# A change to a kernel

A Trainium2 kernel in raw Bass. Each change is traced through the code before it is run; then its result is given, and at the end why.

## The inputs

From the reference program:

~~~python
D_MODEL = 1024
BATCH = 1
SEQ = 2048
DEPTH = 2
DEC_BATCH = 1
DEC_SEQ = 64
PAST_LEN = 1024
CHUNK = 64
N_MIXERS = 2
E_A = D_MODEL
CONV_W = 31
CONV_STATE = CONV_W - 1
E_B = 2 * D_MODEL
H_B = 8
DH_B = E_B // H_B
SGU_CHUNK = 128
EPS = 1e-6
N_A = (DEPTH + 1) // 2
N_B = DEPTH // 2
kernel_name = "chunk_causal_conformer_gmlp_hybrid_step"
_drawn_inputs = setup_inputs
def setup_inputs(seed: int = 0) -> dict:
    key = jax.random.key(seed)
    ks = jax.random.split(key, 20)
    f32 = jnp.float32
    n = jax.random.normal
    return {
        "x_prompt": n(ks[0], (BATCH, SEQ, D_MODEL), f32),
        "x_sample": n(ks[1], (DEC_BATCH, DEC_SEQ, D_MODEL), f32),
        "state_conv": n(ks[2], (N_A, DEC_BATCH, CONV_STATE, E_A), f32) * 0.5,
        "pre_norm_g": 1.0 + 0.02 * n(ks[3], (DEPTH, D_MODEL), f32),
        "post_norm_g": 1.0 + 0.02 * n(ks[4], (DEPTH, D_MODEL), f32),
        "a_w_in": n(ks[5], (N_A, D_MODEL, 3 * E_A), f32) * D_MODEL ** -0.5,
        "a_conv_w": n(ks[6], (N_A, CONV_W, E_A), f32) * CONV_W ** -0.5,
        "a_conv_b": 0.02 * n(ks[7], (N_A, E_A), f32),
        "a_ln_g": 1.0 + 0.02 * n(ks[8], (N_A, E_A), f32),
        "a_ln_b": 0.02 * n(ks[9], (N_A, E_A), f32),
        "a_w_out": n(ks[10], (N_A, E_A, D_MODEL), f32) * E_A ** -0.5,
        "b_w_in": n(ks[11], (N_B, D_MODEL, 3 * E_B), f32) * D_MODEL ** -0.5,
        "b_ln_g": 1.0 + 0.02 * n(ks[12], (N_B, E_B), f32),
        "b_ln_b": 0.02 * n(ks[13], (N_B, E_B), f32),
        "b_w_s": n(ks[14], (N_B, H_B, SGU_CHUNK, SGU_CHUNK), f32) * SGU_CHUNK ** -0.5,
        "b_s_bias": 1.0 + 0.02 * n(ks[15], (N_B, H_B, SGU_CHUNK), f32),
        "b_w_out": n(ks[16], (N_B, E_B, D_MODEL), f32) * E_B ** -0.5,
    }
def setup_inputs(seed=0):
    import zlib
    import numpy as np
    out = dict(_drawn_inputs(seed))
    spreads = {}
    factors = {'post_norm_g': 2.692,
     'a_ln_g': 2.868,
     'a_ln_b': 3.126,
     'b_ln_g': 2.904,
     'b_ln_b': 2.776,
     'b_s_bias': 6.014}
    for name, (base, spread) in spreads.items():
        noise = np.random.default_rng([zlib.crc32(name.encode()), seed]).standard_normal(out[name].shape)
        drawn = base * np.exp(spread * noise) if base else spread * noise
        out[name] = __import__('jax').numpy.asarray(drawn.astype(out[name].dtype))
    for name, factor in factors.items():
        out[name] = (out[name] * factor).astype(out[name].dtype)
    return out
~~~

## The kernel

This version passes the check below. Parts that the changes do not touch are left out, as marked.

~~~python
from contextlib import ExitStack
import concourse.bass as bass
from concourse import mybir
P = 128
D = 1024
EA = 1024
EB = 2048
N_PROMPT, N_SAMPLE = 2048, 64
NT = N_PROMPT + N_SAMPLE
TAPS = 31
EVEN, ODD = 16, 15
HIST = TAPS - 1
GROUPS = 8
KD = D // P
KB = EB // P
JA = EA // P
NTILES = 17
PADDED = HIST + N_PROMPT + HIST + N_SAMPLE
EPS = 1e-6
ORG = (0, 1024)
WIDTH = (1024, 1088)
TILES = (range(0, 8), range(8, 17))
CHUNKS = (((0, 512), (512, 512)), ((0, 364), (364, 364), (728, 360)))
NCH = (2, 3)
UNITS_A = 3 * JA
CONV_W = (1024, 1024 + HIST + N_SAMPLE)
NBLK = 2 * JA
AT_EVEN, AT_ODD = 1, 1 + EVEN
AT_Y0 = AT_ODD + ODD
AT_OVER, AT_BOTH = AT_Y0 + 1, AT_Y0 + 2
STEPS = AT_BOTH + EVEN
VW = 512
NQ = EB // VW
TH = tuple(w // 2 for w in WIDTH)
NG = (1, 2)
GW = tuple(t // n for t, n in zip(TH, NG))
SUBS = tuple(KB * n for n in NG)
KH = KD // 2
LEFT = {"M1": "A11", "M2": "A12", "M3": "S4", "M4": "A22", "M5": "S1", "M6": "S2", "M7": "S3"}
RIGHT = {"M1": "B11", "M2": "B21", "M3": "B22", "M4": "T4", "M5": "T1", "M6": "T2", "M7": "T3"}
SLOTS = ("T3", "B11", "T2", "T1", "B21")
# ... lines 42 to 57 stand in the diff
        steps[key] = (k, hi)
        for b in range(NBLK):
            if k <= STEPS * b + AT_Y0 - 1 < hi:
                read.setdefault(key, []).append(b)
            if k <= STEPS * b + STEPS - 1 < hi:
                ends.setdefault(key, []).append(b)
        k = hi
    assert k == NBLK * STEPS
    return steps, read, ends
def build(nc, x, wa_in, wa_out, wb_v, wb_uz, wb_out, hist, conv_w, chan_par, pre_g, post_g, b_gb, ws_t, s_bias,
          consts, y_out, conv_out, v_out):
    fp32 = mybir.dt.float32
    f32r = mybir.dt.float32r
    ALU = mybir.AluOpType
    ACT = mybir.ActivationFunctionType
    c_d = nc.dram_tensor("c_scratch", [JA, P, PADDED], fp32).ap()
    y_d = nc.dram_tensor("y_scratch", [NTILES, P, KD, P], fp32).ap()
    zs_d = nc.dram_tensor("silu_z_scratch", [NTILES, P, KD, P], fp32).ap()
    x1_d = nc.dram_tensor("x1_scratch", [NT, D], fp32).ap()
    v_d = nc.dram_tensor("v_scratch", [NT, EB], fp32).ap()
    s_d = nc.dram_tensor("s_scratch", [NTILES, P, KB, P], fp32).ap()
    ctx = ExitStack()
    with ctx:
        base = (nc.sbuf_base + 31) // 32 * 32
        top = nc.sbuf_usable_end // 32 * 32
# ... lines 83 to 217 left out
        for h, (b22, t4, b22_raw, t4_raw) in enumerate(((r1_at + 49152, r1_at + 53248, r1_at + 59392, m_at + 17920),
                                                        (r1_at + 46080, r1_at + 58880, r1_at + 30464, c_at + 17408))):
            QBh.append({n: at(o, f"{n}h{h}", [P, KH * P], f32r) for n, o in (("B22", b22), ("T4", t4))})
            QBl.append({n: at(o + 2048, f"{n}l{h}", [P, KH * P], f32r) for n, o in (("B22", b22), ("T4", t4))})
            B22r.append([at(w_at + 22528, f"B22r{h}0", [P, KH * P]), at(b22_raw, f"B22r{h}1", [P, KH * P])])
            T4r.append(at(t4_raw, f"T4r{h}", [P, KH * P]))
        def q_raw_of(h, b, j):
            if b in SLOTS:
                return QWr[:, SLOTS.index(b), 1, :]
            return {"B12": B12r, "B22": B22r[h][j % 2], "T4": T4r[h]}[b][:, :]
        QAh, QAl = [], []
        for h, sums in enumerate(((("S1", r1_at, r1_at + 8192), ("S2", r1_at + 32768, r1_at + 40960),
# ... lines 230 to 233 left out
            for i in range(2):
                for k in range(2):
                    part = (slice(None), slice(k * KH, (k + 1) * KH), slice(i * TH[h], (i + 1) * TH[h]))
                    hi[f"A{i + 1}{k + 1}"], lo[f"A{i + 1}{k + 1}"] = HBh[h][part], HBl[h][part]
# ... lines 238 to 240 left out
            hi["S4"], lo["S4"] = hi["A21"], lo["A21"]
# ... lines 242 to 244 left out
        SR = [{"S1": [(all_k, at(r1_at + 8192, "S1r0", [P, KH, TH[0]])[:, :, :])],
               "S2": [(all_k, at(r1_at + 40960, "S2r0", [P, KH, TH[0]])[:, :, :])],
               "S3": [(all_k, at(e_at, "S3r0", [P, KH, TH[0]])[:, :, :])],
               "S4": [(all_k, at(r2_at + KD * WIDTH[0] * 4, "S4r0", [P, KD, WIDTH[0]])[:, 0:KH, TH[0]:])]},
              {"S1": [(all_k, at(r1_at, "S1r1", [P, KH, TH[1]])[:, :, :])],
# ... lines 250 to 252 left out
               "S4": [(all_k, at(c_at + 8704, "S4r1", [P, KH, TH[1]])[:, :, :])]}]
# ... lines 254 to 317 left out
        def unit_a(n):
            return n // UNITS_A, n % UNITS_A // 3, n % 3
        a_pos, a_free, count = {}, [], {"sig": 0, "prod": 0, "zs": 0}
        a_order = [(n, c) for c in range(2) for n in range(3)]
        a_order += [(n, c) for n in range(3, 2 * UNITS_A) for c in range(NCH[n // UNITS_A])]
# ... lines 323 to 327 left out
        def a_end(n):
            return a_pos[n, NCH[n // UNITS_A] - 1] + 1
# ... lines 330 to 360 left out
        def q_split(h, b, j):
            i = SPLITS.index(b) if b in SPLITS else 0 if SLOTS.index(b) < 2 else 1
            return len(SPLITS) * (KB * h + j) + i + 1
        def q_summed(h, b, j):
            return len(SUMS) * (KB * h + j) + SUMS.index(b) + 1
        def q_arrived(h, b, j):
            return (u_raw + [q_raw])[("B11", "B21", "B12", "B22").index(b)], 16 * (KB * h + j + 1)
# ... lines 368 to 383 left out
        ADDED = [[("S1a", 0), ("S1b", 0), ("S1c", 0), ("S2a", 0), ("S2b", 0)]
                 + [(f"S3{c}", i) for c in "abc" for i in range(len(SR[h]["S3"]))]
                 + [(f"S4{c}", 0) for c in "abc"] for h in range(2)]
        SPLIT = [[("S2", 0), ("S1", 0), ("S3", 0), ("S4", 0)],
                 [("S2", 0), ("S3", 0), ("S3", 1), ("S1", 0), ("S4", 0)]]
# ... lines 389 to 430 left out
        def _(sp):
# ... lines 432 to 435 left out
            def a_load(n):
                if n >= 3:
                    sp.wait_ge(a_mm, a_end(n - 3))
                sp.dma_start(kp(raw[n % 3]), wa_in[n % UNITS_A, :, :]).then_inc(a_raw[n % 3], 16)
# ... lines 440 to 449 left out
            def c_loads(key):
                for b in conv_read.get(key, []):
                    if b + 1 < NBLK:
                        c_load(b + 1)
            def wo_load(h, k):
                if k == 0 and h == 0:
                    sp.wait_ge(a_mm, a_end(UNITS_A - 1))
# ... lines 457 to 469 left out
            def o_load_z(t):
# ... lines 471 to 473 left out
                if t == 1:
                    sp.wait_ge(a_mm, a_end(2 * UNITS_A - 1))
# ... lines 476 to 486 left out
            def o_loads(h):
# ... lines 488 to 490 left out
                if h == 0:
                    sp.wait_ge(a_mm, a_end(2 * UNITS_A - 1))
# ... lines 493 to 515 left out
            def q_load(h, b, j):
                if j > 0:
                    if b == "B12":
                        sp.wait_ge(q_sum, q_summed(h, "T3", j - 1))
# ... lines 520 to 523 left out
                if b == "B22" and j > 1:
                    sp.wait_ge(u_lo, q_split(h, "B22", j - 2))
                if b == "B22" and j == 1:
# ... lines 527 to 532 left out
            def v_stage(h):
# ... lines 534 to 539 left out
                for b in ("B12", "B22", "B11", "B21"):
# ... lines 541 to 544 left out
                for q in range(NQ):
                    if 2 <= q + 1 < NQ:
                        v_load(h, q + 1)
                    for i in range(n):
                        if h == 0 and i < 8:
                            c_loads(("V", q, i))
# ... lines 551 to 566 left out
            def wb_load(h, i):
                k, last = K_ORDER[h][i], SUBS[h] - 1
                if h == 0 and k == 0:
                    sp.wait_ge(u_mm, q_mm(h, "M5", last))
                if h == 0 and k == 4:
                    sp.wait_ge(u_mm, q_mm(h, "M4", last))
                    sp.wait_ge(q_add, q_added(h, "C21", last))
                if h == 1 and k == 5:
                    sp.wait_ge(u_mm, q_mm(h, "M7", last))
                if h == 1 and k == 0:
                    sp.wait_ge(u_mm, q_mm(h, "M5", last))
                if h == 1 and k == 3:
                    sp.wait_ge(u_mm, q_mm(h, "M3", last))
                if h == 1 and k == 6:
                    sp.wait_ge(u_mm, q_mm(h, "M4", last))
                    sp.wait_ge(u_mu, q_gated(h, 1, KB - 1))
                sp.dma_start(rawb[k // 8][:, k % 8, :], wb_out[k * P:(k + 1) * P, :]).then_inc(w_raw[k], 16)
            def s_load(t, part=1):
                h, i = half_of(t), t - TILES[half_of(t)][0]
                ks, done = slice(0, KB), b_lds[t % 2]
                if i == 0 and part == 0:
                    ks = slice(0, EARLY)
                    sp.wait_ge(u_sst, 16 * KB * h + 16 * (h + 1) * EARLY)
                    sp.wait_ge(u_mm, q_mm(h, "M7", SUBS[h] - 1))
                if i == 0 and part == 1:
                    ks, done = slice(EARLY, KB), b_ldp
                    sp.wait_ge(u_sst, u_stored(h))
                if i == 1:
                    sp.wait_ge(u_mev, KB * (h + 1))
                    if h == 1:
                        sp.wait_ge(u_vst, 16 * KB)
                if i >= 2:
                    sp.wait_ge(o_main, bi(t) - 1)
                sp.dma_start(st7[t % 2][:, ks, 0:rows(t)], s_d[t, :, ks, 0:rows(t)]).then_inc(done, 16)
            def b_load_x(t):
                if t >= 2:
                    sp.wait_ge(b_st[t % 2], 16 * (t // 2))
                sp.dma_start(x7[t % 2][0:rows(t), :], rows_of(x1_d, t)).then_inc(n1_ld[t % 2], 16)
            def q_stage(h):
                vt_load(h, 0)
                if h == 0:
                    sp.wait_ge(q_slo, s_split(h, "S3"))
                    sbb_load(h)
                for j in range(KB):
                    if j + 1 < KB:
                        for b in ("B12", "B22", "B11", "B21"):
                            q_load(h, b, j + 1)
                        vt_load(h, j + 1)
                    if h == 0:
                        for part in range(3):
                            c_loads(("U", j, part))
# ... lines 618 to 639 stand in the diff
                        o_load_y(10)
                if h == 0:
                    for k in range(KD):
                        wo_load(1, k)
            x_load(0)
            sp.dma_start(con[:, :], consts).then_inc(ld_con, 16)
            sp.dma_start(gpre[:, :], pre_g[0:1, :].to_broadcast([P, D])).then_inc(n1_g, 16)
            for t in range(1, 4):
                x_load(t)
            a_load(0)
            x_load(4)
            a_load(1)
            x_load(5)
            a_load(2)
            for t in range(6, 8):
                x_load(t)
            sp.dma_start(par[:, :], chan_par).then_inc(ld_par, 16)
            sp.dma_start(c_d[:, :, HIST + N_PROMPT:2 * HIST + N_PROMPT], hist).then_inc(ld_hist, 16)
            for t in range(8, 11):
                x_load(t)
            sp.wait_ge(n1_sc, 6)
            sp.dma_start(cw[:, :, :], conv_w).then_inc(ld_cw, 16)
            for n in range(2 * UNITS_A):
                if n + 3 < 2 * UNITS_A:
# ... lines 664 to 669 left out
                c_loads(("A", n))
# ... lines 671 to 686 left out
        def _(pool):
# ... lines 688 to 695 left out
            def c_store(b):
                h, j = b // JA, b % JA
                pool.wait_ge(a_prod, a_count(UNITS_A * h + 3 * j + 1, NCH[h] - 1))
# ... lines 699 to 702 left out
            def z_store(b):
                h, j = b // JA, b % JA
                pool.wait_ge(a_zs, a_count(UNITS_A * h + 3 * j + 2, NCH[h] - 1))
# ... lines 706 to 709 left out
            def y_stores(key):
                for b in conv_ends.get(key, []):
                    h, j = b // JA, b % JA
                    pool.wait_ge(a_conv, b + 1)
                    full, tail = tiled(y_d, h, j)
                    nc.gpsimd.dma_start(full, yc[:, 0:1024].rearrange("p (t n) -> p t n", n=P)).then_inc(a_yst, 16)
                    if h == 1:
                        nc.gpsimd.dma_start(tail, yc[:, 1024 + HIST:CONV_W[1]]).then_inc(a_yst, 16)
# ... lines 718 to 733 left out
            def v_stage(h):
                first, n = TILES[h][0], len(TILES[h])
                for q in range(NQ):
                    for i in range(n):
                        u, t = v_index(h, q, i), first + i
                        pool.wait_ge(v_gel, u + 1)
                        nc.gpsimd.dma_start(v_d[t * P:t * P + rows(t), q * VW:(q + 1) * VW], vb[u % 5][0:rows(t), :])\
                            .then_inc(v_st[u % 5], 16)
                        if h == 0:
                            y_stores(("V", q, i))
                pool.wait_ge(v_agg, first + n)
                s = slice(first, first + n)
                nc.gpsimd.tensor_scalar(vmv[:, s, 1], vmv[:, s, 1], EPS, None, ALU.add).then_inc(v_eps, 1)
                pool.wait_ge(v_eps, h + 1)
                nc.gpsimd.tensor_tensor(vrs[:, s], vmv[:, s, 1], half_neg[:, 0:n], ALU.pow).then_inc(v_rs, 1)
            def s_store(h, j):
                pool.wait_ge(u_mz, KB * h + j + 1)
                full, tail = tiled(s_d, h, j)
                nc.gpsimd.dma_start(full, m6[:, 0:1024].rearrange("p (t n) -> p t n", n=P)).then_inc(u_sst, 16)
                if h == 1:
                    nc.gpsimd.dma_start(tail, m6[:, 1024:1088]).then_inc(u_sst, 16)
            def u_stage(h):
                for j in range(KB):
                    if j >= 1:
                        s_store(h, j - 1)
                    if h == 1:
                        pool.wait_ge(u_vo, j + 1)
                        nc.gpsimd.dma_start(v_out[:, j * P:(j + 1) * P], vo[:, :]).then_inc(u_vst, 16)
                    if h == 0:
                        for part in range(3):
# ... lines 764 to 769 stand in the diff
                    pool.wait_ge(o_post, bi(t) + 1)
                    nc.gpsimd.dma_start(rows_of(y_out, t), x7[t % 2][0:rows(t), :]).then_inc(b_st[t % 2], 16)
                    if h == 0:
                        y_stores(("B", i))
                        if i in (5, 6):
                            ln_rsqrt(i + 3)
            nc.gpsimd.memset(half_neg[:, :], -0.5).then_inc(c_neg, 1)
            pool.wait_ge(c_neg, 1)
            for t in range(9):
                n1_rsqrt(t)
            for n in range(2 * UNITS_A):
                h, j, m = unit_a(n)
                for i in (2 * n, 2 * n + 1):
                    if 9 + i < NTILES:
                        n1_rsqrt(9 + i)
                if m == 1:
                    c_store(JA * h + j)
                if m == 2:
                    z_store(JA * h + j)
                y_stores(("A", n))
                if n in (44, 45):
                    ln_rsqrt(n - 44)
            pool.wait_ge(a_cst, c_stored(NBLK - 1))
            nc.gpsimd.dma_start(conv_out[:, :, 0, :], c_d[:, :, N_PROMPT:N_PROMPT + HIST].rearrange("j p n -> p j n"))\
# ... lines 794 to 811 left out
        def _(act):
# ... lines 813 to 828 left out
            def a_chunk(n, c):
# ... lines 830 to 842 left out
                if c == (1 if n < 3 else 0):
                    if 3 <= n + 2 < 2 * UNITS_A:
# ... lines 845 to 903 left out
            def v_stage(h):
# ... lines 905 to 915 left out
                for q in range(NQ):
                    for i in range(n):
                        if q + 1 < NQ and i < KD:
                            v_high(h, q + 1, i)
                        if q + 1 == NQ and i == 2:
                            q_high(h, SPLITS[0], 0)
                            q_high(h, SPLITS[1], 0)
                        if q + 1 == NQ and i == (5, 3)[h]:
                            s_high(h, "S2")
                        if h == 0 and q + 1 == NQ and i == 6:
                            s_high(h, "S1")
# ... lines 927 to 941 left out
            def q_high(h, b, j):
                if b == SPLITS[0]:
                    act.wait_ge(q_sum, q_summed(h, "T3", j))
                    act.wait_ge(*q_arrived(h, "B11", j))
                elif b == SPLITS[1]:
                    act.wait_ge(q_sum, q_summed(h, "T1", j))
                    act.wait_ge(*q_arrived(h, "B21", j))
                elif b == "B22":
                    act.wait_ge(*q_arrived(h, b, j))
                else:
                    act.wait_ge(q_sum, q_summed(h, b, j))
                if b in SPLITS[0:2]:
                    out, raw = QW[:, b, 0, :], QWr[:, b, 1, :]
                else:
                    out, raw = QBh[h][b][:, :], q_raw_of(h, b, j)
                    if j > 0:
                        act.wait_ge(u_mm, q_mm(h, {"B22": "M3", "T4": "M4"}[b], q_last(h, j - 1)))
                    else:
                        act.wait_ge(v_mm, V_DONE[h])
                        if h == 1:
                            act.wait_ge(q_slo, s_split(h, "S3"))
                nc.scalar.activation(out, raw, ACT.Copy).then_inc(u_hi, 1)
            def s_high(h, n):
                if (h, n) not in ((0, "S2"), (1, "S2"), (0, "S1")):
                    act.wait_ge(v_mm, V_DONE[h])
                step = {"S1": "S2b", "S2": "S2b", "S3": "S3c", "S4": "S4c"}[n]
                act.wait_ge(q_s, s_added(h, step, len(SR[h][n]) - 1))
                for ks, raw in SR[h][n]:
                    nc.scalar.activation(QAh[h][n][:, ks, :], raw, ACT.Copy).then_inc(q_shi, 1)
# ... lines 971 to 984 left out
            def copy_m7(h, sub):
                act.wait_ge(u_mm, q_mm(h, "M7", sub))
                if sub >= 2:
                    act.wait_ge(q_add, q_added(h, "C21", sub - 2))
                nc.scalar.activation(m7[h][sub % 2][:, :], PS[:, 4, 0:GW[h]], ACT.Copy).then_inc(q_copy, 1)
            def gelu_11(h, sub):
                j = sub // NG[h]
                act.wait_ge(u_mm, q_mm(h, "M2", sub))
                if j > 0:
                    act.wait_ge(u_mu, q_gated(h, 0, j - 1))
                if sub == 0:
                    act.wait_ge(v_mm, V_DONE[h])
                nc.scalar.activation(gu[h][:, q_cols(h, 0, sub)], PS[:, 0, 0:GW[h]], ACT.Gelu).then_inc(u_gel, 1)
            def gelu_21(h, sub):
                act.wait_ge(q_add, q_added(h, "C21", sub))
                c = gu[h][:, q_cols(h, 1, sub)]
                nc.scalar.activation(c, c, ACT.Gelu).then_inc(u_gel, 1)
            def silu_22(h, sub):
                act.wait_ge(q_add, q_added(h, "C22", sub))
                c = sz[:, q_cols(h, 1, sub)]
                nc.scalar.activation(c, c, ACT.Silu).then_inc(u_silu, 1)
            def silu_12(h, sub):
                j = sub // NG[h]
                act.wait_ge(u_mm, q_mm(h, "M3", sub))
                if j > 0:
                    act.wait_ge(u_mz, KB * h + j)
                if sub == 0:
                    act.wait_ge(v_bn, V_DONE[h])
                    for s, v in enumerate(v_stored(h)):
                        act.wait_ge(v_st[s], v)
                nc.scalar.activation(sz[:, q_cols(h, 0, sub)], PS[:, 3, 0:GW[h]], ACT.Silu).then_inc(u_silu, 1)
            def q_stage(h):
                last = SUBS[h] - 1
                s_high(h, "S3")
                copy_ab(h, 0)
# ... lines 1020 to 1034 stand in the diff
                    if first:
                        q_high(h, SPLITS[1], j)
                    copy_ab(h, sub)
                    copy_m7(h, sub)
                    if h == 0:
                        v_norm(j)
                    silu_12(h, sub - 1)
                    if first:
                        q_high(h, "B22", j)
                        q_high(h, "T4", j)
# ... lines 1045 to 1054 stand in the diff
                b_high(h, 0)
# ... lines 1056 to 1061 stand in the diff
                act.wait_ge(*wb_arrived(h, k))
                nc.scalar.activation(Wbh[k // 8][:, k % 8, :], rawb[k // 8][:, k % 8, :], ACT.Copy).then_inc(b_hi, 1)
            def t_high(t, part=1):
                h, i = half_of(t), t - TILES[half_of(t)][0]
                ks = slice(0, KB)
                if i == 0 and part == 0:
                    ks = slice(0, EARLY)
                    act.wait_ge(u_mm, q_mm(h, "M5", SUBS[h] - 1))
                if i == 0 and part == 1:
                    ks = slice(EARLY, KB)
                    act.wait_ge(b_ldp, 16 * (h + 1))
                else:
                    act.wait_ge(b_lds[t % 2], 16 * (t // 2 + 1))
                if i >= 2:
                    act.wait_ge(o_main, bi(t) - 1)
                n = rows(t)
                nc.scalar.activation(s7h[t % 2][:, ks, 0:n], st7[t % 2][:, ks, 0:n], ACT.Copy).then_inc(b_sh, 1)
            def b_square(t):
                act.wait_ge(o_main, bi(t) + 1)
                if t > TILES[half_of(t)][0]:
                    act.wait_ge(o_sq, bi(t))
                if t > TILES[half_of(t)][0] + 1:
                    act.wait_ge(o_r2, bi(t) - 1)
                n, s = rows(t), t % 2
                b = b_pair(t)
# ... lines 1087 to 1096 stand in the diff
                    b_square(t)
                    if i + 2 < n:
                        t_high(t + 2)
                    if h == 0 and i == 5:
                        o_silu(8)
                    if h == 0 and i == 6:
                        for k in range(KD):
                            wo_high(1, k)
                            if k == 1:
                                o_high(8)
                            if k == 3:
                                o_silu(9)
            n1_square(0)
            n1_square(1)
            for t in range(8):
                n1_high(t)
                if t in (1, 3, 5):
                    a_high(t // 2)
                if t + 2 < 9:
                    n1_square(t + 2)
            for n, c in a_order:
                a_chunk(n, c)
                if c < NCH[1] - 1:
                    continue
# ... lines 1121 to 1136 left out
        def _(dve):
# ... lines 1138 to 1197 left out
            def fill(key):
                conv_steps(*steps_at.get(key, (0, 0)))
            def a_chunk(n, c):
# ... lines 1201 to 1203 left out
                k0, k1 = steps_at.get(("A", n), (0, 0))
                conv_steps(k0 + (k1 - k0) * c // NCH[h], k0 + (k1 - k0) * (c + 1) // NCH[h])
                if c == (1 if n < 3 else 0):
                    if 3 <= n + 2 < 2 * UNITS_A:
# ... lines 1208 to 1304 left out
            def v_stage(h):
# ... lines 1306 to 1317 left out
                for q in range(NQ):
                    for i in range(n):
# ... lines 1320 to 1326 left out
                        if h == 0 and i < 8:
                            fill(("V", q, i))
# ... lines 1329 to 1371 left out
            def u_mixed(h, j):
                dve.wait_ge(u_add, KB * h + j + 1)
                if j >= 1:
                    dve.wait_ge(u_sst, 16 * j if h == 0 else 16 * KB + 32 * j)
                b, g1 = MIX, par[:, P_BG + j:P_BG + j + 1]
                dve.wait_ge(u_mix, KB * h + j + 1)
                if h == 1:
                    nc.vector.scalar_tensor_tensor(out=m6[:, 1024:1088], in0=PS[:, 5, 0:N_SAMPLE], scalar=g1,
                                                   in1=addj[:, 0:N_SAMPLE], op0=ALU.mult, op1=ALU.add)
                nc.vector.scalar_tensor_tensor(
                    out=m6[:, 0:1024].rearrange("p (a n) -> p a n", n=P),
                    in0=banks(b).rearrange("p (a n) -> p a n", n=P), scalar=g1,
                    in1=addj[:, :].unsqueeze(1).to_broadcast([P, 8, P]), op0=ALU.mult, op1=ALU.add).then_inc(u_mev, 1)
            def q_add_up(h, b, j):
                if b == "T3":
                    dve.wait_ge(*q_arrived(h, "B22", j))
                    dve.wait_ge(*q_arrived(h, "B12", j))
                    if j > 0:
                        dve.wait_ge(u_mm, q_mm(h, "M7", q_last(h, j - 1)))
                    one_in, two_in, op = "B22", "B12", ALU.subtract
                if b == "T2":
                    dve.wait_ge(*q_arrived(h, "B11", j))
                    dve.wait_ge(q_sum, q_summed(h, "T3", j))
                    if j > 0:
                        dve.wait_ge(u_mm, q_mm(h, "M6", q_last(h, j - 1)))
                    one_in, two_in, op = "T3", "B11", ALU.add
                if b == "T1":
                    dve.wait_ge(q_sum, q_summed(h, "T2", j))
                    if j > 0:
                        dve.wait_ge(u_mm, q_mm(h, "M5", q_last(h, j - 1)))
                    one_in, two_in, op = "B22", "T2", ALU.subtract
                if b == "T4":
                    dve.wait_ge(*q_arrived(h, "B21", j))
                    if j > 0:
                        dve.wait_ge(u_lo, q_split(h, "T4", j - 1))
                    one_in, two_in, op = "B21", "T2", ALU.subtract
                nc.vector.tensor_tensor(q_raw_of(h, b, j), q_raw_of(h, one_in, j), q_raw_of(h, two_in, j), op)\
                    .then_inc(q_sum, 1)
            def q_low(h, b, j):
                dve.wait_ge(q_sum, q_summed(h, "T2" if b == SPLITS[0] else "T4", j))
                dve.wait_ge(u_hi, q_split(h, b, j))
                if b in SPLITS[0:2]:
                    out, raw, hi = QW[:, b, 1, :], QWr[:, b, 1, :], QW[:, b, 0, :]
                else:
                    out, raw, hi = QBl[h][b][:, :], q_raw_of(h, b, j), QBh[h][b][:, :]
                split_low(out, raw, hi, u_lo)
            def s_add(h, step):
                n = step[0:2]
                first = {"S1a": ("A21h", "A22h", ALU.add), "S2a": ("S1", "A11h", ALU.subtract),
                         "S3a": ("A11h", "A21h", ALU.subtract), "S4a": ("A12h", "S2h", ALU.subtract)}
                more = {"S1b": ("A21l", ALU.add), "S1c": ("A22l", ALU.add), "S2b": ("A11l", ALU.subtract),
                        "S3b": ("A11l", ALU.add), "S3c": ("A21l", ALU.subtract), "S4b": ("A12l", ALU.add),
                        "S4c": ("S2l", ALU.subtract)}
                def part(name, ks):
                    if name == "S1":
                        return SR[h]["S1"][0][1]
                    return (QAh if name[-1] == "h" else QAl)[h][name[0:-1]][:, ks, :].bitcast(fp32)
                for i, (ks, raw) in enumerate(SR[h][n]):
                    if step == "S1a":
                        dve.wait_ge(v_mm, v_index(h, NQ - 1, 0))
                    if step == "S2a":
                        dve.wait_ge(q_s, s_added(h, "S1c"))
                    if step == "S4a":
                        dve.wait_ge(q_shi, s_split(h, "S2"))
                        if h == 0:
                            dve.wait_ge(v_mm, V_DONE[h])
                            dve.wait_ge(q_s, s_added(h, "S3c"))
                    if step == "S4c":
                        dve.wait_ge(q_slo, s_split(h, "S2"))
                    if step in first:
                        one_in, two_in, op = first[step]
                        one, two = part(one_in, ks), part(two_in, ks)
                    else:
                        two_in, op = more[step]
                        dve.wait_ge(q_s, s_added(h, f"{n}{chr(ord(step[2]) - 1)}", i))
                        one, two = raw, part(two_in, ks)
                    nc.vector.tensor_tensor(raw, one, two, op).then_inc(q_s, 1)
# ... lines 1449 to 1452 left out
            def q_ahead(h, i):
                if i == 0:
                    q_add_up(h, "T3", 0)
                    s_add(h, "S1a")
                if h == 1 and i == 0:
                    s_add(h, "S1b")
                if i == 1:
                    q_add_up(h, "T2", 0)
                    q_add_up(h, "T1", 0)
                    s_add(h, "S1c" if h else "S1b")
                if h == 1 and i == 1:
                    s_add(h, "S2a")
                if i == 2:
                    q_add_up(h, "T4", 0)
                    s_add(h, "S2b" if h else "S1c")
                if h == 1 and i == 2:
                    s_add(h, "S3a")
                if i == 3:
                    q_low(h, SPLITS[0], 0)
                    q_low(h, SPLITS[1], 0)
                if h == 0:
                    if i == 3:
                        s_add(h, "S2a")
                    if i == 4:
                        s_add(h, "S2b")
                    if i == 5:
                        s_add(h, "S3a")
                        s_low(h, "S2")
                    if i == 6:
                        s_add(h, "S3b")
                        s_low(h, "S1")
                    if i == 7:
                        s_add(h, "S3c")
                else:
                    if i == 4:
                        s_low(h, "S2")
                        s_add(h, "S3b")
                    if i == 5:
                        s_add(h, "S3c")
                        s_add(h, "S4a")
                    if i == 6:
                        s_add(h, "S4b")
                        s_add(h, "S4c")
# ... lines 1496 to 1504 left out
                    .then_inc(q_add, 1)
            def add_21(h, sub):
                j = sub // NG[h]
                dve.wait_ge(u_mm, q_mm(h, "M4", sub))
                if j > 0:
                    dve.wait_ge(u_mu, q_gated(h, 1, j - 1))
                nc.vector.tensor_tensor(gu[h][:, q_cols(h, 1, sub)], PS[:, 1 + sub % 2, 0:GW[h]], m7[h][sub % 2][:, :],
                                        ALU.add).then_inc(q_add, 1)
            def q_gate_u(h, part, j):
                c = slice(part * TH[h], (part + 1) * TH[h])
                dve.wait_ge(u_gel, q_gel(h, ("C11", "C21")[part], q_last(h, j)))
                dve.wait_ge(u_mev, KB * h + j + 1)
                nc.vector.tensor_tensor(m6[:, c], m6[:, c], gu[h][:, c], ALU.mult).then_inc(u_mu, 1)
            def q_gate_z(h, j):
                dve.wait_ge(u_silu, q_silu(h, "C12", q_last(h, j)))
                dve.wait_ge(u_mu, q_gated(h, 1, j))
                c = slice(0, WIDTH[h])
                nc.vector.tensor_tensor(m6[:, c], m6[:, c], sz[:, c], ALU.mult).then_inc(u_mz, 1)
            def q_stage(h):
                first, last = TILES[h][0], SUBS[h] - 1
                s_low(h, "S3")
                if h == 0:
                    dve.wait_ge(v_rs, 1)
                    nc.vector.scalar_tensor_tensor(out=vneg[:, :], in0=vmv[:, 0:8, 0], scalar=-1.0, in1=vrs[:, 0:8],
# ... lines 1529 to 1538 stand in the diff
                for j in range(KB):
                    if j > 0:
                        p = q_last(h, j - 1)
                        if h == 1:
                            u_mixed(h, j - 1)
                        add_22(h, p)
                        q_add_up(h, "T1", j)
                        q_add_up(h, "T4", j)
                        if h == 0:
                            u_mixed(h, j - 1)
# ... lines 1549 to 1555 stand in the diff
                        add_21(h, p)
                        q_low(h, "B22", j)
# ... lines 1558 to 1564 stand in the diff
                        q_gate_u(h, 1, j - 1)
                        q_gate_z(h, j - 1)
                    fill(("U", j, 2) if h == 0 else None)
                    if h == 1:
                        add_22(h, 2 * j)
                        v_norm(j)
                        u_add_bias(h, j)
                        if j + 1 < KB:
                            q_add_up(h, "T3", j + 1)
                        add_21(h, 2 * j)
# ... lines 1575 to 1586 stand in the diff
            def b_low(h, i):
                k = K_ORDER[h][i]
                dve.wait_ge(b_hi, KB * h + i + 1)
                split_low(Wbl[k // 8][:, k % 8, :], rawb[k // 8][:, k % 8, :], Wbh[k // 8][:, k % 8, :], b_lo)
            def t_low(t, part=1):
                dve.wait_ge(b_sh, b_split(t, part))
                i, n = t % 2, rows(t)
                ks = slice(0, KB)
                if t == TILES[half_of(t)][0]:
                    ks = (slice(0, EARLY), slice(EARLY, KB))[part]
                split_low(s7l[i][:, ks, 0:n], st7[i][:, ks, 0:n], s7h[i][:, ks, 0:n], b_sl)
            def b_gain(t):
                n = rows(t)
                if t > 0:
                    dve.wait_ge(o_post, bi(t))
                dve.wait_ge(o_sq, bi(t) + 1)
                nc.vector.tensor_tensor(t7[0:n, :], banks(b_pair(t))[0:n, :], gpb[0:n, :], ALU.mult).then_inc(o_pm, 1)
            def b_post_norm(t):
                n, s = rows(t), t % 2
                dve.wait_ge(o_r2, bi(t) + 1)
                dve.wait_ge(o_pm, bi(t) + 1)
                dve.wait_ge(n1_ld[s], 16 * (x_loads(s) + t // 2 + 1))
                nc.vector.scalar_tensor_tensor(out=x7[s][0:n, :], in0=t7[0:n, :], scalar=r27[0:n, s:s + 1],
# ... lines 1610 to 1620 stand in the diff
                    if h == 0 and i == n - 1:
                        for k in range(KD):
                            wo_low(1, k)
                    b_gain(t)
                    b_post_norm(t)
                    k0, k1 = steps_at.get(("B", i), (0, 0)) if h == 0 else (0, 0)
                    conv_steps(k0, min(k0 + 5, k1))
                    if i + 2 < n:
                        t_low(t + 2)
                    conv_steps(min(k0 + 5, k1), k1)
                    if h == 0 and 4 <= i < 7:
                        o_step(1, i - 7)
            nc.vector.memset(vmv[:, :, :], 0.0).then_inc(v_zero, 1)
            dve.wait_ge(n1_g, 16)
            n1_scale(0)
            n1_scale(1)
            for t in range(8):
                n1_low(t)
                if t in (1, 3, 5):
                    a_low(t // 2)
                if t + 2 < 9:
                    n1_scale(t + 2)
            for i, n in ((0, HIST), (CONV_W[0] + HIST, 2), (CONV_W[1] + HIST, 2)):
                nc.vector.memset(cp[:, i:i + n], 0.0).then_inc(c_pad, 1)
# ... lines 1645 to 1663 left out
        def _(pe):
# ... lines 1665 to 1678 left out
            def a_chunk(n, c):
                h, s = n // UNITS_A, n % 3
# ... lines 1681 to 1689 left out
                if n == UNITS_A and c == 0:
# ... lines 1691 to 1719 left out
            def n2_transpose(t):
# ... lines 1721 to 1723 left out
                if t == 0:
                    pe.wait_ge(a_zs, a_count(2 * UNITS_A - 1, 2))
# ... lines 1726 to 1900 left out
            def b_first_tiles(h):
                first, last_sub = TILES[h][0], SUBS[h] - 1
                steps = []
                for i in range(KB):
                    steps += [(first, i)] + [(first + 1, i - LAG)] * (i >= LAG)
                steps += [(first + 1, i) for i in range(KB - LAG, KB)]
                for t, i in steps:
# ... lines 1908 to 1913 left out
                    if t == first and i == EARLY:
# ... lines 1915 to 2033 left out
~~~

## The check

Each version is built for the chip and then run in the instruction-level simulator with its race detector on. The run must end, and the outputs must be finite and agree with the reference within bounds. A version can fail by a data race, a semaphore race, a deadlock, NaN or inf, wrong values, a read of memory that it has not written, or a refusal by the build. The simulator fills memory that was never written with NaN and refuses most reads of bytes that still belong to an earlier tile.

## Change 1, to the kernel above

~~~diff
--- before.py
+++ after.py
@@ -42,16 +42,16 @@
 SPLITS = (slice(0, 2), slice(2, 5), "B22", "T4")
 SUMS = ("T3", "T2", "T1", "T4")
 K_ORDER = (tuple(range(KB)), (5, 0, 1, 2, 3, 4, 6, 7) + tuple(range(8, KB)))
-EARLY, LAG = 14, 10
+EARLY, LAG = 14, 14
 P_CONVB, P_LNG, P_LNB, P_BG, P_BB = 0, 8, 16, 24, 40
 NPAR = 56
 def rows(t):
     return N_SAMPLE if t == NTILES - 1 else P
 def conv_plan():
-    room = [(("A", n), 6 if n < 6 else 7 if n >= 44 else 11 if n < 24 else 12) for n in range(4, 2 * UNITS_A - 2)]
+    room = [(("A", n), 6 if n < 6 else 7 if n >= 44 else 11 if n < 15 else 12) for n in range(4, 2 * UNITS_A - 2)]
     room += [(("V", q, i), 3 if q == 0 else 5) for q in range(NQ - 1) for i in range(8)]
     room += [(("U", j, part), 3) for j in range(KB) for part in range(3)]
-    room += [(("B", t), 20) for t in range(5)]
+    room += [(("B", -1), 16)] + [(("B", t), 21) for t in range(4)]
     steps, read, ends, k = {}, {}, {}, 0
     for key, n in room:
         hi = min(k + n, NBLK * STEPS)
@@ -618,22 +618,24 @@
             def b_stage(h):
                 first, n = TILES[h][0], len(TILES[h])
                 s_load(first, 0)
-                for i in range(10):
+                for i in range(KB):
                     wb_load(h, i)
-                s_load(first, 1)
-                s_load(first + 1)
-                for i in range(10, KB):
-                    wb_load(h, i)
+                    if i == 11:
+                        s_load(first, 1)
+                    if i == 13:
+                        s_load(first + 1)
                 sp.dma_start(gpb[:, :], post_g[1:2, :].to_broadcast([P, D])).then_inc(b_g, 16)
                 b_load_x(first)
                 b_load_x(first + 1)
+                if h == 0:
+                    c_loads(("B", -1))
                 for i in range(n):
                     if i + 2 < n:
                         s_load(first + i + 2)
                         b_load_x(first + i + 2)
                     if h == 0:
                         c_loads(("B", i))
-                    if h == 0 and i == 4:
+                    if h == 0 and i == 3:
                         o_load_y(8)
                         o_load_z(8)
                         o_load_y(9)
@@ -764,6 +766,8 @@
                             y_stores(("U", j, part))
                 s_store(h, KB - 1)
             def b_stage(h):
+                if h == 0:
+                    y_stores(("B", -1))
                 for i, t in enumerate(TILES[h]):
                     pool.wait_ge(o_sq, bi(t) + 1)
                     rsqrt(ss7[:, t % 2:t % 2 + 1], r27[:, t % 2:t % 2 + 1], rows(t), o_eps2, o_r2, bi(t) + 1)
@@ -1020,15 +1024,17 @@
                 if h == 1:
                     s_high(h, "S1")
                 copy_bc(h, 0)
-                copy_m7(h, 0)
-                gelu_11(h, 0)
                 if h == 0:
                     v_norm(0)
+                    gelu_11(h, 0)
+                    copy_m7(h, 0)
+                    q_high(h, SPLITS[0], 1)
+                else:
+                    copy_m7(h, 0)
+                    gelu_11(h, 0)
                 s_high(h, "S4")
                 q_high(h, "B22", 0)
                 q_high(h, "T4", 0)
-                if h == 0:
-                    q_high(h, SPLITS[0], 1)
                 for sub in range(1, last + 1):
                     j, first = sub // NG[h], sub % NG[h] == 0
                     silu_22(h, sub - 1)
@@ -1045,10 +1051,10 @@
                     if sub % NG[h] == NG[h] - 1 and j + 1 < KB:
                         q_high(h, SPLITS[0], j + 1)
                     copy_bc(h, sub)
+                    if h == 0:
+                        gelu_21(h, sub - 1)
                     if sub == last:
                         t_high(TILES[h][0], 0)
-                    if h == 0:
-                        gelu_21(h, sub - 1)
                     gelu_11(h, sub)
                     if h == 1:
                         gelu_21(h, sub - 1)
@@ -1056,6 +1062,7 @@
                 silu_22(h, last)
                 b_high(h, 1)
                 silu_12(h, last)
+                b_high(h, 2)
                 gelu_21(h, last)
             def b_high(h, i):
                 k = K_ORDER[h][i]
@@ -1087,10 +1094,11 @@
                 square_mean(t7b[0:n, :], banks(b)[0:n, :], ss7[0:n, s:s + 1], o_sq)
             def b_stage(h):
                 first, n = TILES[h][0], len(TILES[h])
-                for i in range(2, KB):
+                for i in range(3, KB):
                     b_high(h, i)
-                    if i == 9:
+                    if i == 11:
                         t_high(first, 1)
+                    if i == 13:
                         t_high(first + 1)
                 for i in range(n):
                     t = first + i
@@ -1529,10 +1537,15 @@
                                                    op0=ALU.mult, op1=ALU.mult).then_inc(v_neg, 1)
                 if h == 1:
                     s_low(h, "S1")
+                if h == 0:
+                    s_add(h, "S4a")
+                    s_add(h, "S4b")
                 u_sums(h)
                 if h == 0:
-                    for c in "abc":
-                        s_add(h, f"S4{c}")
+                    q_add_up(h, "T3", 1)
+                    q_add_up(h, "T2", 1)
+                    q_low(h, SPLITS[0], 1)
+                    s_add(h, "S4c")
                 s_low(h, "S4")
                 q_low(h, "B22", 0)
                 q_low(h, "T4", 0)
@@ -1549,7 +1562,7 @@
                         q_low(h, SPLITS[1], j)
                         q_gate_u(h, 0, j - 1)
                     fill(("U", j, 0) if h == 0 else None)
-                    if h == 0 and j + 1 < KB:
+                    if h == 0 and 0 < j < KB - 1:
                         q_add_up(h, "T3", j + 1)
                     fill(("U", j, 1) if h == 0 else None)
                     if j > 0:
@@ -1558,7 +1571,7 @@
                         q_low(h, "T4", j)
                     if h == 0:
                         u_add_bias(h, j)
-                        if j + 1 < KB:
+                        if 0 < j < KB - 1:
                             q_add_up(h, "T2", j + 1)
                             q_low(h, SPLITS[0], j + 1)
                     if j > 0:
@@ -1575,12 +1588,13 @@
                         if j + 1 < KB:
                             q_add_up(h, "T2", j + 1)
                             q_low(h, SPLITS[0], j + 1)
-                u_mixed(h, KB - 1)
                 add_22(h, last)
                 t_low(first, 0)
+                b_low(h, 0)
+                u_mixed(h, KB - 1)
                 q_gate_u(h, 0, KB - 1)
-                b_low(h, 0)
                 b_low(h, 1)
+                b_low(h, 2)
                 add_21(h, last)
                 q_gate_u(h, 1, KB - 1)
                 q_gate_z(h, KB - 1)
@@ -1610,11 +1624,14 @@
                                                in1=x7[s][0:n, :], op0=ALU.mult, op1=ALU.add).then_inc(o_post, 1)
             def b_stage(h):
                 first, n = TILES[h][0], len(TILES[h])
-                for i in range(2, KB):
+                for i in range(3, KB):
                     b_low(h, i)
-                    if i == 9:
+                    if i == 11:
                         t_low(first, 1)
+                    if i == 13:
                         t_low(first + 1)
+                if h == 0:
+                    fill(("B", -1))
                 dve.wait_ge(b_g, 16 * (h + 1))
                 for i in range(n):
                     t = first + i
~~~

### Trace

1. The diff, hunk by hunk.
   - Constants: `LAG` 10 to 14. In `conv_plan`, units 15..23 get 12 steps, there is a new key `("B", -1)` with 16, and B keys 0..3 get 21.
   - SP `b_stage`: `s_load(first, 1)` moves after `wb_load` 11 and `s_load(first + 1)` after 13. `c_loads(("B", -1))` is new, and `o_load_y(8)` moves to i == 3.
   - Pool: `y_stores(("B", -1))`.
   - ACT `q_stage` head, h == 0: `v_norm(0)`, `gelu_11`, `copy_m7`, then `q_high(SPLITS[0], 1)`, now before `s_high(h, "S4")` and the B22/T4 highs (QW, `u_hi`, `q_s`).
   - ACT last trip, h == 0: `gelu_21` before `t_high`; tail: `b_high(h, 2)` added. `b_stage` starts at 3, with `t_high` at 11 and 13.
   - DVE `q_stage` head, h == 0: S4a and S4b before `u_sums`; then T3(1), T2(1), `q_low(SPLITS[0], 1)`, and only then S4c (`q_sum`, `u_hi`, `u_lo`, `q_s`).
   - DVE loop, h == 0: T3 and T2 ahead only for 0 < j < KB-1. Tail: `u_mixed` after `t_low` and `b_low(0)`, plus `b_low(h, 2)`. `b_stage` mirrors ACT and adds `fill(("B", -1))`.

2. Conv plan. `AT_Y0` = 32, `STEPS` = 34 + 16 = 50, so 16 blocks need 800 steps. New room: A 12 + 9·11 + 29·12 + 14 = 473; V 24 + 80 = 104, giving 577; U 144, giving 721; B(-1) to 737, B0 to 758, B1 to 779, B2 to 800, B3 empty. The assert `k == NBLK * STEPS` holds.

3. Does the new key lose a load or a store? Block 14's read step is 700 + 31 = 731, in B(-1), so `c_loads(("B", -1))` issues `c_load(15)`. Block 14 ends at 749 (B0) and block 15 at 799 (B2); Pool calls `y_stores(("B", i))` for both, and B(-1) has no end. SP reaches the key after all `wb_load`s, which are what DVE needs before its `fill`. The last y store precedes the i == 3 `o_load_y(8)` in plan order; the body of `o_load_y` is left out. Nothing fails in the printed part.

4. `LAG` 14 in `b_first_tiles`: trips i = 0..13 give only `(first, i)`; i = 14 and 15 add `(first + 1, 0)` and `(first + 1, 1)`; the last loop gives 2..15. All 16 are covered. DVE lows run to 13, then `t_low(first + 1)`, then 14 and 15, with no printed wait on PE. The PE waits are in left-out lines, but nothing in these counts disagrees.

5. The head of `q_stage`, h = 0, by `u_hi` values. `q_split` returns `len(SPLITS) * (KB * h + j) + i + 1`. With 4 splits: SPLITS[0] j0 = 1, SPLITS[1] j0 = 2, B22 j0 = 3, T4 j0 = 4, SPLITS[0] j1 = 5. Each `q_high` ends with `.then_inc(u_hi, 1)`. Before the change ACT issued them in exactly this order: two in `v_stage`, then B22, T4, then `q_high(h, SPLITS[0], 1)`. The formula matches the passing code.

6. New ACT order: `v_stage` gives `u_hi` = 2. In `q_stage`: `s_high S3`, copies, `v_norm(0)`, `gelu_11`, `copy_m7`, `q_high(SPLITS[0], 1)` giving `u_hi` = 3, then `s_high(h, "S4")`, and only after it B22(0) = 4 and T4(0) = 5. Does the count still name the right increment? No: value 3 is now SPLITS[0] of j1, and value 5 comes only with T4 of j0.

7. New DVE order: S4a, S4b, `u_sums`, `q_add_up T3(1)`, `q_add_up T2(1)`, `q_low(h, SPLITS[0], 1)`, S4c. The sums are in count order: j0 gave 4, T3(1) makes 5, T2(1) makes 6, and `q_summed(0, "T2", 1)` = 4 + 1 + 1 = 6, so the first wait of `q_low` is met. The second is `dve.wait_ge(u_hi, q_split(h, b, j))` = `u_hi >= 5`.

8. Can `u_hi` reach 5 there? The two missing increments are B22(0) and T4(0), both behind `s_high(h, "S4")` on ACT. That function sets `step` to "S4c" and executes `act.wait_ge(q_s, s_added(h, step, ...))`. `q_s` is raised by `nc.vector.tensor_tensor(raw, one, two, op).then_inc(q_s, 1)` in `s_add`, and `ADDED` puts S4c last. The S4c add is on DVE behind `q_low(SPLITS[0], 1)`. So DVE waits for ACT's fourth and fifth `u_hi` increments, and ACT waits for DVE's S4c.

9. Is there an escape? The Trainium skill's PSUM page says the ScalarE and VectorE queues are strict FIFO, so neither engine can pass its blocked instruction. Could another increment fill `u_hi`? Among the printed lines only `q_high` raises it, and the old sequence needed exactly five calls for value 5, so hidden extra increments would contradict the old numbering. Could `q_s` reach the S4c value early? The printed increments come only from `s_add`, one per listed part, and all DVE calls before the block end at S4b. Should an earlier wait (M7(0), or the B22 load for j = 1) fail to clear, that is still a stall of the same kind.

10. Without the cycle, B22(0)'s low half would also be unsound: `q_low(h, "B22", 0)` waits `u_hi >= 3`, which SPLITS[0] of j1 meets. DVE never gets that far.

11. The tail. `t_low` and `b_low(0)` before `u_mixed(15)`: `t_high(first, 0)` needs M5 and M7 of the last sub and stores 0..13, none of which is u_mixed(15) by a printed line. `b_high(h, 2)` now precedes `gelu_21(last)`, so it is no longer behind the M4 and C21 waits. What Wbh slot 2 overlays is left out, so this remains only possible.

12. Ranking: the `u_hi`/`q_s` cycle at the head of `q_stage` for h = 0 follows from program order alone, on every schedule, and comes before the tail of step 11. The forecast is a stall in which DVE sits at `u_hi >= 5` with `u_hi` at 3 and ACT sits at the S4c count of `q_s`.

Verdict before the run: it deadlocks (chance of passing: 3 in 100).

### Result

The version deadlocked.

~~~text
DeadlockException: Deadlock detected!
simulate(): machine quiescent with 7 timeline(s) still parked — deadlock:
  Core 0: DVE waits for ACT, ACT waits for DVE.
  Core 0: DVE is stuck at I-6586 (TensorTensor, kernel.py:1147): u_hi (Sem210) is 3 and must be >= 5. ACT I-2671 (Activation, kernel.py:967) would add 1, but comes 2 instructions after I-2668, where ACT is stuck; 124 more instructions would add to it.
  Core 0: ACT is stuck at I-2668 (Activation, kernel.py:974): q_s (Sem237) is 10 and must be >= 11. DVE I-6589 (TensorTensor, kernel.py:1456) would add 1, but comes 2 instructions after I-6586, where DVE is stuck; 14 more instructions would add to it.
  Core 0: PL is stuck at I-1485 (DMACopy, kernel.py:754): u_mz (Sem216) is 0 and must be >= 1. DVE I-6676 (TensorTensor, kernel.py:1530) would add 1, but comes 53 instructions after I-6586, where DVE is stuck; 31 more instructions would add to it.
  Core 0: PE is stuck at I-14259 (EventSemaphore, just before kernel.py:1683): u_lo (Sem211) is 2 and must be >= 5. DVE I-6586 (TensorTensor, kernel.py:1147) would add 1, but DVE is stuck at it; 125 more instructions would add to it.
  Core 0: SP is stuck at I-519 (EventSemaphore, just before kernel.py:449): a_tap (Sem131) is 566 and must be >= 571. DVE I-6599 (TensorScalarPtr, kernel.py:1174) would add 1, but comes 8 instructions after I-6586, where DVE is stuck; 217 more instructions would add to it.
~~~

## Trying a fix

Steps 6 to 8 found it: DVE needs `u_hi` 5 at 3; ACT needs `q_s` 11 at 10. PE's `u_lo` 5 at 2 is the same slip. `q_split` must number the new order, which both engines share; moving the calls back would undo the change.

~~~diff
--- before.py
+++ after.py
@@ -361,5 +361,6 @@
         def q_split(h, b, j):
             i = SPLITS.index(b) if b in SPLITS else 0 if SLOTS.index(b) < 2 else 1
-            return len(SPLITS) * (KB * h + j) + i + 1
+            n = len(SPLITS) * (KB * h + j) + i + 1
+            return {3: 4, 4: 5, 5: 3}.get(n, n)
         def q_summed(h, b, j):
             return len(SUMS) * (KB * h + j) + SUMS.index(b) + 1
~~~

SPLITS[0] of j = 1 becomes 3, B22(0) 4 and T4(0) 5 on both `u_hi` and `u_lo`; h = 1 starts at 65 and keeps its counts. DVE passes at 3 and reaches S4c, which frees ACT. The risk is a left-out wait that counts without `q_split` or relied on 5 covering T4(0), and likely overlays around the new `b_high(h, 2)` in the tail. The printed orders otherwise agree, so a pass is more likely than not. Chance of passing: 72 in 100.

The patched version passed the check.

The run confirms that the renumbering ends the deadlock; the patched version was not run on a chip. It cures the fault and keeps the moved calls, at the price of three literal counts in `q_split`. "PE's `u_lo` 5 at 2 is the same slip" guesses at a left-out wait: the message shows only PE behind DVE's I-6586. "moving the calls back would undo the change" is too strong: putting `q_high` and `q_low` of SPLITS[0] for j = 1 after T4(0) undoes those lines alone.

## Why change 1 failed

Where the compute instructions of one in-order engine raise a semaphore, a wait for a count names an increment only by its place in that engine's order of issue, so `q_split` has to follow that order on ACT and on DVE. The rule comes from the code's own waits; the Trainium skill's PSUM page states that ScalarE and VectorE queues are strict FIFO. Before the change both engines issued B22(0) and T4(0) first, and DVE issued S4c ahead of all three lows. A chip would therefore hang too (not run).

The trace in hindsight. The forecast was right, and steps 6 to 9 decided it. Step 11 has one false detail: "What Wbh slot 2 overlays". That holds for h = 0 only; for h = 1, `K_ORDER[1][2]` is 1, so `b_high(h, 2)` writes slot 1. Its doubt rested on left-out lines. The patched version keeps that tail, so the check finds no fault there. The plan and `LAG` of steps 2 to 4 also stand in the patched version; step 3 left the body of `o_load_y` open and step 4 the PE waits. Step 10 is false where it calls B22(0)'s low half unsound. The mismatched count, `u_hi >= 3` met by SPLITS[0] of j = 1, is real in the failing version, but DVE must first pass `u_hi >= 5` in `q_low(h, SPLITS[0], 1)`, and by then B22(0) and T4(0) have completed on ACT. The mismatch is absent from the patched version, where `q_split` gives B22(0) the count 4.

To carry over. When an increment on a counting semaphore that joins two in-order engines is moved past another, earlier or later, recount which call supplies each value. Then check that no call supplying an awaited value sits behind a wait on something that the waiting engine issues later.
